# Reordering the hand-off from token routing to the first expert: scatter and padding semaphores, first weight splits, sorted-row loads

A Trainium2 kernel in raw Bass, reviewed for correctness before it was run.

## The reference

~~~python
import math
import jax
import jax.numpy as jnp
from jax import lax
import numpy as np
D_MODEL = 1024
BATCH = 1
SEQ = 128
DEPTH = 1
DEC_BATCH = 1
DEC_SEQ = 256
PAST_LEN = 128
GRID_W = 64
D_SSM = 512
SSM_GROUP = 16
N_SSM_GROUPS = D_SSM // SSM_GROUP
SSM_STATE = 64
N_DIR = 2
D_GMLP = D_MODEL - D_SSM
GMLP_HEADS = 4
GMLP_HEAD_DIM = D_GMLP // GMLP_HEADS
CHUNK = 128
D_MIX = D_SSM + D_GMLP
D_IN = D_SSM + 2 * D_GMLP
N_EXPERTS = 16
N_EXPERT_GROUPS = 4
EXPERTS_PER_GROUP = N_EXPERTS // N_EXPERT_GROUPS
TOP_K = 2
D_EXPERT = 512
N_MOD = 6
EPS = 1e-6
DT_MIN = 1e-3
DT_MAX = 1e-1
kernel_name = "hybrid_s5_gmlp_grouped_moe_diffusion_step"
def _rmsnorm(x, w):
    xf = x.astype(jnp.float32)
    y = xf * lax.rsqrt(jnp.mean(xf * xf, axis=-1, keepdims=True) + EPS)
    return (y * w.astype(jnp.float32)).astype(x.dtype)
def _lin_combine(left, right):
    a_l, b_l = left
    a_r, b_r = right
    return a_r * a_l, a_r * b_l + b_r
def _scan_direction(ug, abar, bbar, cm, s0, reverse):
    L = ug.shape[1]
    bu = jnp.einsum('gnh,blgh->blgn', bbar, ug)
    first = L - 1 if reverse else 0
    last = 0 if reverse else L - 1
    bu = bu.at[:, first].add(abar[None] * s0)
    a = jnp.broadcast_to(abar, bu.shape)
    _, s = lax.associative_scan(_lin_combine, (a, bu), axis=1, reverse=reverse)
    y = jnp.real(jnp.einsum('ghn,blgn->blgh', cm, s))
    return y, s[:, last]
def _ssm_mixer(u, s0, a_re, a_im, log_dt, b_re, b_im, c_re, c_im, d, w_glu):
    bsz, L = u.shape[0], u.shape[1]
    f32 = jnp.float32
    A = lax.complex(a_re.astype(f32), a_im.astype(f32))
    dt = jnp.exp(log_dt.astype(f32))[..., None]
    abar = jnp.exp(A * dt)
    bbar = ((abar - 1.0) / A)[..., None] * lax.complex(b_re.astype(f32), b_im.astype(f32))
    cm = lax.complex(c_re.astype(f32), c_im.astype(f32))
    uf = u.astype(f32)
    ug = uf.reshape(bsz, L, N_SSM_GROUPS, SSM_GROUP).astype(jnp.complex64)
    y_f, s_f = _scan_direction(ug, abar[0], bbar[0], cm[0], s0[:, 0], False)
    y_b, s_b = _scan_direction(ug, abar[1], bbar[1], cm[1], s0[:, 1], True)
    y = (y_f + y_b).reshape(bsz, L, D_SSM) + d.astype(f32) * uf
    y = jax.nn.gelu(y)
    y = y * jax.nn.sigmoid(y @ w_glu.astype(f32))
    st = jnp.stack([s_f, s_b], axis=1)
    return y.astype(u.dtype), jnp.real(st), jnp.imag(st)
def _gmlp_mixer(u, v, ln_w, ln_b, w_s, b_s):
    bsz, L = u.shape[0], u.shape[1]
    vf = v.astype(jnp.float32)
    mu = jnp.mean(vf, axis=-1, keepdims=True)
    var = jnp.mean(jnp.square(vf - mu), axis=-1, keepdims=True)
    vn = ((vf - mu) * lax.rsqrt(var + EPS) * ln_w.astype(jnp.float32) + ln_b.astype(jnp.float32)).astype(u.dtype)
    vc = vn.reshape(bsz, L // CHUNK, CHUNK, GMLP_HEADS, GMLP_HEAD_DIM)
    s = jnp.einsum('hpq,bcqhd->bcphd', w_s, vc) + jnp.transpose(b_s)[None, None, :, :, None]
    return u * s.reshape(bsz, L, D_GMLP)
def _moe(h, router_w, router_b, w_gate, w_up, w_down):
    T = h.shape[0]
    scores = jax.nn.sigmoid((h @ router_w).astype(jnp.float32))
    sel = scores + router_b.astype(jnp.float32)
    grouped = sel.reshape(T, N_EXPERT_GROUPS, EXPERTS_PER_GROUP)
    gscore = lax.top_k(grouped, TOP_K)[0].sum(-1)
    g = jnp.argmax(gscore, axis=-1)
    in_group = jnp.take_along_axis(grouped, g[:, None, None], axis=1)[:, 0]
    _, loc = lax.top_k(in_group, TOP_K)
    expert = g[:, None] * EXPERTS_PER_GROUP + loc
    w = jnp.take_along_axis(scores, expert, axis=1)
    w = w / jnp.sum(w, axis=-1, keepdims=True)
    gates = jnp.sum(jax.nn.one_hot(expert, N_EXPERTS, dtype=jnp.float32) * w[..., None], axis=1)
    hg = jnp.einsum('td,edf->tef', h, w_gate)
    hu = jnp.einsum('td,edf->tef', h, w_up)
    act = jax.nn.silu(hg) * hu * gates[..., None].astype(h.dtype)
    return jnp.einsum('tef,efd->td', act, w_down)
def _layer(x, mod, s0, lp, router_w, router_b):
    shift1, scale1, gate1, shift2, scale2, gate2 = [m[:, None, :] for m in jnp.split(mod, N_MOD, axis=-1)]
    h = _rmsnorm(x, lp['norm1_w']) * (1.0 + scale1) + shift1
    z = h @ lp['w_in']
    u_ssm = z[..., :D_SSM]
    zg = jax.nn.gelu(z[..., D_SSM:])
    u_g, v_g = zg[..., :D_GMLP], zg[..., D_GMLP:]
    y_ssm, st_re, st_im = _ssm_mixer(u_ssm, s0, lp['a_re'], lp['a_im'], lp['log_dt'], lp['b_re'], lp['b_im'],
                                     lp['c_re'], lp['c_im'], lp['d'], lp['w_glu'])
    y_g = _gmlp_mixer(u_g, v_g, lp['ln_w'], lp['ln_b'], lp['w_s'], lp['b_s'])
    x = x + gate1 * (jnp.concatenate([y_ssm, y_g], axis=-1) @ lp['w_out'])
    h2 = _rmsnorm(x, lp['norm2_w']) * (1.0 + scale2) + shift2
    moe_out = _moe(h2.reshape(-1, D_MODEL), router_w, router_b, lp['w_gate'], lp['w_up'], lp['w_down'])
    x = x + gate2 * moe_out.reshape(x.shape)
    return x, st_re, st_im
def setup_inputs(seed: int = 0) -> dict:
    key = jax.random.key(seed)
    ks = jax.random.split(key, 32)
    f32 = jnp.float32
    nrm = lambda k, shape, s: jax.random.normal(k, shape, f32) * s
    n_idx = jnp.arange(SSM_STATE, dtype=f32)
    a_im_base = math.pi * n_idx
    return {
        "x_prompt": nrm(ks[0], (BATCH, SEQ, D_MODEL), 1.0),
        "x_sample": nrm(ks[1], (DEC_BATCH, DEC_SEQ, D_MODEL), 1.0),
        "c": nrm(ks[2], (DEC_BATCH, D_MODEL), 1.0),
        "state_ssm_re": nrm(ks[3], (DEC_BATCH, DEPTH, N_DIR, N_SSM_GROUPS, SSM_STATE), 0.1),
        "state_ssm_im": nrm(ks[4], (DEC_BATCH, DEPTH, N_DIR, N_SSM_GROUPS, SSM_STATE), 0.1),
        "c_ctx": nrm(ks[5], (D_MODEL,), 1.0),
        "norm1_w": 1.0 + nrm(ks[6], (DEPTH, D_MODEL), 0.02),
        "norm2_w": 1.0 + nrm(ks[7], (DEPTH, D_MODEL), 0.02),
        "w_mod": nrm(ks[8], (DEPTH, D_MODEL, N_MOD * D_MODEL), 0.5 * D_MODEL ** -0.5),
        "b_mod": nrm(ks[9], (DEPTH, N_MOD * D_MODEL), 0.02),
        "w_in": nrm(ks[10], (DEPTH, D_MODEL, D_IN), D_MODEL ** -0.5),
        "ssm_a_re": -0.5 + nrm(ks[11], (DEPTH, N_DIR, N_SSM_GROUPS, SSM_STATE), 0.01),
        "ssm_a_im": a_im_base + nrm(ks[12], (DEPTH, N_DIR, N_SSM_GROUPS, SSM_STATE), 0.01),
        "ssm_log_dt": jax.random.uniform(ks[13], (DEPTH, N_DIR, N_SSM_GROUPS), f32, math.log(DT_MIN), math.log(DT_MAX)),
        "ssm_b_re": nrm(ks[14], (DEPTH, N_DIR, N_SSM_GROUPS, SSM_STATE, SSM_GROUP), (0.5 / SSM_GROUP) ** 0.5),
        "ssm_b_im": nrm(ks[15], (DEPTH, N_DIR, N_SSM_GROUPS, SSM_STATE, SSM_GROUP), (0.5 / SSM_GROUP) ** 0.5),
        "ssm_c_re": nrm(ks[16], (DEPTH, N_DIR, N_SSM_GROUPS, SSM_GROUP, SSM_STATE), (0.5 / SSM_STATE) ** 0.5),
        "ssm_c_im": nrm(ks[17], (DEPTH, N_DIR, N_SSM_GROUPS, SSM_GROUP, SSM_STATE), (0.5 / SSM_STATE) ** 0.5),
        "ssm_d": nrm(ks[18], (DEPTH, D_SSM), 1.0),
        "w_glu": nrm(ks[19], (DEPTH, D_SSM, D_SSM), D_SSM ** -0.5),
        "gmlp_ln_w": 1.0 + nrm(ks[20], (DEPTH, D_GMLP), 0.02),
        "gmlp_ln_b": nrm(ks[21], (DEPTH, D_GMLP), 0.02),
        "gmlp_w_s": nrm(ks[22], (DEPTH, GMLP_HEADS, CHUNK, CHUNK), CHUNK ** -0.5),
        "gmlp_b_s": 1.0 + nrm(ks[23], (DEPTH, GMLP_HEADS, CHUNK), 0.02),
        "w_out": nrm(ks[24], (DEPTH, D_MIX, D_MODEL), D_MIX ** -0.5),
        "router_w": nrm(ks[25], (D_MODEL, N_EXPERTS), D_MODEL ** -0.5),
        "router_b": nrm(ks[26], (N_EXPERTS,), 0.01),
        "w_gate": nrm(ks[27], (DEPTH, N_EXPERTS, D_MODEL, D_EXPERT), D_MODEL ** -0.5),
        "w_up": nrm(ks[28], (DEPTH, N_EXPERTS, D_MODEL, D_EXPERT), D_MODEL ** -0.5),
        "w_down": nrm(ks[29], (DEPTH, N_EXPERTS, D_EXPERT, D_MODEL), D_EXPERT ** -0.5),
        "final_norm_w": 1.0 + nrm(ks[30], (D_MODEL,), 0.02),
    }
def reference(x_prompt, x_sample, c, state_ssm_re, state_ssm_im, c_ctx, norm1_w, norm2_w, w_mod, b_mod, w_in,
              ssm_a_re, ssm_a_im, ssm_log_dt, ssm_b_re, ssm_b_im, ssm_c_re, ssm_c_im, ssm_d, w_glu,
              gmlp_ln_w, gmlp_ln_b, gmlp_w_s, gmlp_b_s, w_out, router_w, router_b, w_gate, w_up, w_down,
              final_norm_w):
    f32 = jnp.float32
    bsz_p = x_prompt.shape[0]
    zero_state = lax.complex(jnp.zeros((bsz_p, N_DIR, N_SSM_GROUPS, SSM_STATE), f32),
                             jnp.zeros((bsz_p, N_DIR, N_SSM_GROUPS, SSM_STATE), f32))
    xp = x_prompt
    xs = x_sample
    new_re = []
    new_im = []
    for l in range(DEPTH):
        lp = {
            'norm1_w': norm1_w[l], 'norm2_w': norm2_w[l], 'w_in': w_in[l],
            'a_re': ssm_a_re[l], 'a_im': ssm_a_im[l], 'log_dt': ssm_log_dt[l],
            'b_re': ssm_b_re[l], 'b_im': ssm_b_im[l], 'c_re': ssm_c_re[l], 'c_im': ssm_c_im[l],
            'd': ssm_d[l], 'w_glu': w_glu[l], 'ln_w': gmlp_ln_w[l], 'ln_b': gmlp_ln_b[l],
            'w_s': gmlp_w_s[l], 'b_s': gmlp_b_s[l], 'w_out': w_out[l],
            'w_gate': w_gate[l], 'w_up': w_up[l], 'w_down': w_down[l],
        }
        mod_ctx = jax.nn.silu(c_ctx)[None, :] @ w_mod[l] + b_mod[l]
        xp, st_re, st_im = _layer(xp, mod_ctx, zero_state, lp, router_w, router_b)
        new_re.append(st_re)
        new_im.append(st_im)
        mod_lat = jax.nn.silu(c) @ w_mod[l] + b_mod[l]
        s0 = lax.complex(state_ssm_re[:, l].astype(f32), state_ssm_im[:, l].astype(f32))
        xs, _, _ = _layer(xs, mod_lat, s0, lp, router_w, router_b)
    y_prompt = _rmsnorm(xp, final_norm_w)
    y_sample = _rmsnorm(xs, final_norm_w)
    new_state_ssm_re = jnp.stack(new_re, axis=1)
    new_state_ssm_im = jnp.stack(new_im, axis=1)
    return (y_prompt, y_sample, new_state_ssm_re, new_state_ssm_im)
_drawn_inputs = setup_inputs
def setup_inputs(seed=0):
    import zlib
    import numpy as np
    out = dict(_drawn_inputs(seed))
    spreads = {}
    factors = {'state_ssm_re': 8.0,
     'state_ssm_im': 56.832,
     'norm1_w': 2.888,
     'ssm_a_re': 70.496,
     'ssm_c_re': 3.423,
     'ssm_c_im': 2.979,
     'gmlp_ln_w': 25.217,
     'gmlp_ln_b': 24.249,
     'gmlp_b_s': 21.552,
     'final_norm_w': 7.41,
     'norm2_w': 8.0,
     'router_b': 5.271}
    for name, (base, spread) in spreads.items():
        noise = np.random.default_rng([zlib.crc32(name.encode()), seed]).standard_normal(out[name].shape)
        drawn = base * np.exp(spread * noise) if base else spread * noise
        out[name] = jnp.asarray(drawn.astype(out[name].dtype))
    for name, factor in factors.items():
        out[name] = (out[name] * factor).astype(out[name].dtype)
    return out
~~~

## The kernel before

This version passed the check below.

Parts that the change does not touch are left out, as marked.

~~~python
from contextlib import ExitStack
import concourse.bass as bass
from concourse import mybir
F32 = mybir.dt.float32
F32R = mybir.dt.float32r
I32 = mybir.dt.int32
U32 = mybir.dt.uint32
ALU = mybir.AluOpType
ACT = mybir.ActivationFunctionType
AX = mybir.AxisListType
P = 128
D = 1024
KD = D // P
DS = 512
NT = 3
CH = 4
NC = 97
TOK = NC * CH
T0 = [0, 132, 260]
GP = 16
Q = 2 * GP
ROWS = 98
LAT = 33
HEADS = 4
NE = 16
DE = 512
PAIRS = 2 * NT * P
SORTED = PAIRS + P
UNIT = 4096
EPS = 1e-6
PI = 3.141592653589793
BIG = 1.0e30
# ... lines 33 to 41 left out
def build(nc, io):
    ctx = ExitStack()
    with ctx:
        sems = {}
        def S(name):
            if name not in sems:
                sems[name] = ctx.enter_context(nc.semaphore(name))
            return sems[name]
        arena = ctx.enter_context(nc.sbuf_tensor("arena", [P, 9 * UNIT + 16128], F32))
        arena_base = nc.sbuf_base - (9 * UNIT + 16128) * 4
        n_i = ctx.enter_context(nc.sbuf_tensor("n_i", [P, NE], I32))
        off_i = ctx.enter_context(nc.sbuf_tensor("off_i", [P, NE], I32))
        pos_u = ctx.enter_context(nc.sbuf_tensor("pos_u", [P, 8], U32))
        wts = ctx.enter_context(nc.sbuf_tensor("wts", [P, 8], F32))
        psum = ctx.enter_context(nc.psum_tensor("psum", [P, 8, 512], F32))
# ... lines 57 to 71 left out
        F = 9 * UNIT
        X = view(F, NT, D)
        h1T = view(F + 3072, KD, TOK)
        yT = h1T
        U = view(F + 6176, GP, NC)
        L = view(F + 7728, GP, P)
# ... lines 78 to 82 left out
        BT = view(slot(7), 2, Q, 16)
        Bb = view(slot(7) + 1024, 2, Q, 16)
        Cbd = view(slot(8) + 2048, 2, Q, 32)
        CA = view(slot(3), 2, Q, P)
        BB = [view(slot(5), Q, P), view(slot(2), Q, P)]
        rawB = arena[0:64, slot(6):slot(6) + 2048]
        rawC = arena[0:64, F + 7728:F + 7728 + 2048]
        CT = view(F + 9776, 2, Q, 16)
# ... lines 91 to 93 left out
        V = view(slot(5), 2 * ROWS, 32)
# ... lines 95 to 106 left out
        g2rows = view(slot(0), 2, D)
        h2 = view(slot(6), NT, D)
        h2T = view(F + 3072, KD, NT * P)
        hsr = view(slot(7), 6, D)
# ... lines 111 to 121 left out
        def overlay(name, off, *dims):
            return nc.alloc_sbuf_tensor_at(name, [P, *dims], F32, offset=arena_base + 4 * off)
        raw = {"gate": overlay("gate_raw", slot(0), KD, DE), "up": overlay("up_raw", slot(1), KD, DE),
               "down": overlay("down_raw", slot(2), 4, D)}
        hTs = overlay("sorted_rows", F + 3072, KD, SORTED)
        wsplit = {"gate": split_pair("gate", slot(3), KD, DE), "up": split_pair("up", slot(5), KD, DE),
                  "down": split_pair("down", slot(7), 4, D)}
        xs = split_pair("x", F + 10240, KD, P)
# ... lines 130 to 176 left out
        hsd = nc.dram_tensor("sorted_tokens", (SORTED, D), F32, kind="Internal").ap()
        modd = nc.dram_tensor("modulation_rows", (6, 2, D), F32, kind="Internal").ap()
        ysd = nc.dram_tensor("sorted_outputs", (SORTED, D), F32, kind="Internal").ap()
# ... lines 180 to 191 left out
        RING = 2
        NPRE = 13
# ... lines 194 to 225 left out
        def _(sp):
# ... lines 227 to 232 left out
            for i, name in enumerate(("ssm_b_re", "ssm_b_im")):
                sp.dma_start(rawB[32 * i:32 * i + 32, :],
                             io[name][0].rearrange("d (g t) n h -> (d g) (t n h)", t=2)).then_inc(S("b_in"), 16)
            prologue_unit(1)
            for i, name in enumerate(("ssm_c_re", "ssm_c_im")):
                for g in range(2):
                    sp.dma_start(rawC[32 * i:32 * i + 32, :].rearrange("q (h t n) -> q t h n", h=16, t=2)[:, g],
                                 io[name][0].rearrange("d (g t) h n -> (d g) t h n", t=2)[:, g]
                                 ).then_inc(S("c_in"), 16)
            for i in range(2, 7):
                prologue_unit(i)
            sp.wait_ge(S("params_done"), 1)
            sp.dma_start(wglu, io["w_glu"][0].rearrange("(k p) n -> p k n", p=P)).then_inc(S("wglu_in"), 16)
            sp.dma_start(lnw, io["gmlp_ln_w"][0].partition_broadcast(P)).then_inc(S("ln_in"), 16)
            sp.dma_start(lnb, io["gmlp_ln_b"][0].partition_broadcast(P)).then_inc(S("ln_in"), 16)
            sp.dma_start(bsr, io["gmlp_b_s"][0].partition_broadcast(P)).then_inc(S("ln_in"), 16)
            sp.wait_ge(S("bt_ready"), 16)
            sp.dma_start(wsraw, io["gmlp_w_s"][0].rearrange("h p q -> p h q")).then_inc(S("ws_in"), 16)
            prologue_unit(7)
            prologue_unit(8)
            sp.wait_ge(S("v_ready"), 16)
            for h in range(2):
                sp.dma_start(wout[h], w_out[:, :, h * 512:h * 512 + 512]).then_inc(S("wout_in"), 16)
            for i in range(9, 15):
                prologue_unit(i)
            def load(name, e):
                w = {"gate": wg, "up": wu, "down": wd}[name]
                c = raw[name].shape[1] // 2
                for half in range(2):
                    if not isinstance(e, int) or e > 0:
                        sp.wait_ge(S(f"{name}_lo"), (e - 1) * 2 + half + 1)
                    k = slice(half * c, (half + 1) * c)
                    src = w[:, e, k, :] if isinstance(e, int) else \
                        w[:, bass.ds(e, 1), k, :].rearrange("p o k n -> p (o k) n")
                    sp.dma_start(raw[name][:, k, :], src).then_inc(S(f"{name}_in{half}"), 16)
            sp.wait_ge(S("y_ready"), 4)
            sp.wait_ge(S("modd_in2"), 16)
            sp.dma_start(g1rows.rearrange("p a b -> p (a b)"),
                         modd[2].rearrange("s d -> (s d)").partition_broadcast(P)).then_inc(S("g1_in"), 16)
            sp.wait_ge(S("yt_done"), 4)
            sp.dma_start(n2rows, io["norm2_w"][0].partition_broadcast(P)).then_inc(S("n2_in"), 16)
            for i, m in enumerate((4, 3)):
                sp.wait_ge(S(f"modd_in{m}"), 16)
                sp.dma_start(abrows[:, i].rearrange("p a b -> p (a b)"),
                             modd[m].rearrange("s d -> (s d)").partition_broadcast(P)).then_inc(S("ab_in"), 16)
            sp.wait_ge(S("unit_used"), 15)
            sp.wait_ge(S("modd_in5"), 16)
            for name in ("gate", "up", "down"):
                load(name, 0)
            load("gate", 1)
            for t in range(6):
                if t == 0:
                    sp.wait_ge(S("tok_sent"), 16 * 7)
                sp.dma_start(hsr[:, t, :], hsd[t * P:(t + 1) * P, :]).then_inc(S(f"hs_in{t}"), 16)
            with sp.Fori(1, NE - 1) as e:
                load("up", e)
                load("down", e)
                load("gate", e + 1)
            load("up", NE - 1)
            load("down", NE - 1)
            sp.wait_ge(S("gate_lo"), 2 * NE)
            sp.dma_start(g2rows.rearrange("p a b -> p (a b)"),
                         modd[5].rearrange("s d -> (s d)").partition_broadcast(P)).then_inc(S("g2_in"), 16)
            sp.wait_ge(S("up_lo"), 2 * NE)
            sp.dma_start(fnw, io["final_norm_w"].partition_broadcast(P)).then_inc(S("fnw_in"), 16)
            sp.wait_ge(S("states_copied"), 1)
            for ri, name in enumerate(("out_re", "out_im")):
                dst = io[name].rearrange("a b d (g t) n -> (a b d g) (t n)", t=2)
                sp.dma_start(dst, statesT[32 * ri:32 * ri + 32, :]).then_inc(S("out_done"), 16)
            for t in range(NT):
                sp.wait_ge(S("final_done"), t + 1)
                dst = io["out_p"][0] if t == 0 else io["out_s"][0, (t - 1) * P:t * P, :]
                sp.dma_start(dst, X[:, t, :]).then_inc(S("out_done"), 16)
            sp.wait_ge(S("out_done"), 16 * 5)
        @block.tensor
        def _(pe):
            mm, tr = nc.tensor.matmul, nc.tensor.transpose
            pe.wait_ge(S("ident_ready"), 1)
            pe.wait_ge(S("vec_in"), 5 * 16)
            pe.wait_ge(S("d_in"), 4 * 16)
            tr(bank[7][:, 0:96], vrows[0:96, :], ident[0:96, 0:96]).then_inc(S("vec_ready"), 1)
            pe.wait_ge(S("a_in"), 4 * 16)
            tr(bank[6][:, 0:P], arow[:, :], ident[:, :])
            pe.wait_ge(S("adt_done"), 1)
            tr(bank[6][:, P:P + 64], adrow[0:64, :], ident[0:64, 0:64]).then_inc(S("acol_ready"), 1)
            def unit_wait(i):
                pe.wait_ge(S(f"unit_in{i % RING}"), 16 * (i // RING + 1))
                return view(slot(i % RING), KD, 512)
            def modulation(i, b, bias):
                w = unit_wait(i)
                out = bank[b][0:2, :]
                for k in range(KD):
                    last = mm(out, sil[:, k, :], w[:, k, :], start=(k == 0), stop=(k == KD - 1 and not bias))
                if bias:
                    last.then_inc(S("unit_used"), 1)
                    for kk in range(4):
                        c = 32 + 4 * units[i][1] + kk
                        last = mm(out[:, kk * P:(kk + 1) * P], vecT[:, c:c + 1].broadcast_to([P, 2]), ident[:, :],
                                  start=False, stop=(kk == 3))
                return last
            pe.wait_ge(S("sil_ready"), 1)
            pe.wait_ge(S("small_copied"), 1)
            modulation(0, 4, False).then_inc(S("unit_used"), 1)
            modulation(1, 7, False).then_inc(S("unit_used"), 1)
# ... lines 337 to 474 left out
            for n in range(6):
                t, h = divmod(n, 2)
                pe.wait_ge(S("h2_done"), t + 1)
                if n >= 4:
                    pe.wait_ge(S("h2t_copied"), n - 3)
                for kk in range(4):
                    k = 4 * h + kk
                    last = tr(bank[n % 4][:, kk * P:(kk + 1) * P], h2[:, t, k * P:(k + 1) * P], ident[:, :])
                last.then_inc(S("h2t_ready"), 1)
            pe.wait_ge(S("h2t_copied"), 6)
# ... lines 485 to 518 left out
            def one_pass(p, e):
                f, i = fam(p), nth(p, e)
                pe.wait_ge(S(f"x_lo_{f}"), i + 1)
                for k in range(KD):
                    if p == 0 and k % 4 == 0:
                        pe.wait_ge(S("gate_lo"), e * 2 + k // 4 + 1)
                    last = split_product(bank[0][:, :], xs, wsplit["gate"], k, slice(0, DE), k == 0, k == KD - 1)
                last.then_inc(S(f"gate_done_{f}"), 1)
                for k in range(KD):
                    if p == 0 and k % 4 == 0:
                        pe.wait_ge(S("up_lo"), e * 2 + k // 4 + 1)
                    last = split_product(bank[1][:, :], xs, wsplit["up"], k, slice(0, DE), k == 0, k == KD - 1)
                last.then_inc(S(f"up_done_{f}"), 1)
                for half in range(2):
# ... lines 533 to 565 left out
        def _(act):
            A = nc.scalar.activation
# ... lines 568 to 629 left out
            for t in range(NT):
                act.wait_ge(S("zv_ready") if t < 2 else S("unit_used"), t + 1 if t < 2 else 7)
                A(vn[:, t, :], bank[(7, 4, 5)[t]][:, :], ACT.Gelu_apprx_tanh).then_inc(S("vg_done"), 1)
            def ln_root():
                act.wait_ge(S("ln_var"), 1)
                A(st[:, 16:19], st[:, 12:15], ACT.Sqrt, bias=epsc[:, 0:1]).then_inc(S("ln_root"), 1)
            for i in range(8):
                m = (2, 4, 3, 5)[i // 2]
                c = (i // 2) % 3 * D + (i % 2) * 512
                if i == 6:
                    act.wait_ge(S("modd_in2"), 16)
                if i == NPRE - 7:
                    ln_root()
                act.wait_ge(S("mrow_ready"), i + 1)
                A(mrow[:, c:c + 512], bank[i % 2][0:2, :], ACT.Copy).then_inc(S("mrow_done"), 1)
                if i % 2 == 1:
                    act.wait_ge(S("mrow_done"), i + 5)
                    act.dma_start(modd[m], mrow[:, c - 512:c + 512]).then_inc(S(f"modd_in{m}"), 16)
            act.wait_ge(S("spatial_ready"), 3)
            for b in range(4):
                act.wait_ge(S("y_ready"), b + 1)
                for t in range(CH):
                    A(gT[32 * b:32 * b + 32, :, :].rearrange("p c (j t) -> p t c j", t=CH)[:, t, :, :],
                      bank[b][32 * t:32 * t + 32, 0:4 * NC].rearrange("p (c j) -> p c j", c=4),
                      ACT.Gelu_apprx_tanh).then_inc(S("g_done"), 1)
            for c in range(4):
                act.wait_ge(S("glu_ready"), c + 1)
                A(sgm[:, c, :], bank[c][:, 0:TOK], ACT.Sigmoid).then_inc(S("sgm_done"), 1)
            for t in range(NT):
                act.wait_ge(S("x1_done"), 2 * t + 2)
                a(A(h2[:, t, :], X[:, t, :], ACT.Square, accum_out=st[:, t:t + 1]))
                a.settle()
                A(st[:, 3 + t:4 + t], st[:, t:t + 1], ACT.Sqrt, bias=epsc[:, 0:1],
                  scale=1.0 / D).then_inc(S("root2_done"), 1)
            for n in range(6):
                act.wait_ge(S("h2t_ready"), n + 1)
                t, h = divmod(n, 2)
                A(h2T[:, 4 * h:4 * h + 4, t * P:(t + 1) * P], bank[n % 4][:, :].rearrange("p (a b) -> p a b", a=4),
                  ACT.Copy).then_inc(S("h2t_copied"), 1)
            act.wait_ge(S("logits_ready"), 1)
            A(r1.rearrange("p a b -> p (a b)"), bank[4][:, 0:NT * NE], ACT.Exp, scale=-1.0).then_inc(S("exp_done"), 1)
            def split_hi(name, e, halves=(0, 1)):
                c = raw[name].shape[1] // 2
                for half in halves:
                    act.wait_ge(S(f"{name}_in{half}"), (e + 1) * 16)
                    A(wsplit[name][0][:, half * c:(half + 1) * c, :], raw[name][:, half * c:(half + 1) * c, :],
                      ACT.Copy).then_inc(S(f"{name}_hi"), 1)
            act.wait_ge(S("y_ready"), 4)
            split_hi("gate", 0)
            act.wait_ge(S("tok_sent"), 16 * 7)
            act.wait_ge(S("routed"), 1)
            split_hi("up", 0)
            for n in range(0, 12, 2):
                act.wait_ge(S("hs_ready"), n + 1)
                t, h = divmod(n, 2)
                A(hTs[:, 4 * h:4 * h + 4, t * P:(t + 1) * P], bank[n % 4][:, :].rearrange("p (a b) -> p a b", a=4),
                  ACT.Copy).then_inc(S("hs_copied_a"), 1)
            act.wait_ge(S("int_done"), 1)
            for f in ("first", "more"):
                act.sem_inc(S(f"evac_a_{f}"), 1)
                act.sem_inc(S(f"written_{f}"), 16)
            act.wait_ge(S("pad_done"), 1)
            act.wait_ge(S("hs_copied_v"), 6)
            def stage_x(p, e, start):
                A(xs[0][:, :, :], hTs[:, :, bass.ds(start + P * p, P)], ACT.Copy).then_inc(S(f"x_hi_{fam(p)}"), 1)
            def silu(p, e):
                f = fam(p)
                act.wait_ge(S(f"gate_done_{f}"), nth(p, e) + 1)
                A(sg[:, :], bank[0][:, :], ACT.Silu).then_inc(S(f"silu_done_{f}"), 1)
            def hidden_hi(p, e):
                f, i = fam(p), nth(p, e)
                for half in range(2):
                    act.wait_ge(S(f"tr_done_{f}"), i * 2 + half + 1)
                    A(hs[0][:, 2 * half:2 * half + 2, :],
                      bank[2 + half][:, 0:2 * P].rearrange("p (a b) -> p a b", a=2),
                      ACT.Copy).then_inc(S(f"h_hi_{f}"), 1)
            def evacuate(p, e, start):
                f, i = fam(p), nth(p, e)
                act.wait_ge(S(f"down_done_{f}"), i + 2)
                A(ystage[:, 0:512], bank[4][:, :], ACT.Copy).then_inc(S(f"evac_a_{f}"), 1)
                act.wait_ge(S(f"evac_a_{f}"), i + 2)
                act.wait_ge(S(f"evac_v_{f}"), i + 2)
                act.dma_start(ysd[bass.ds(start + P * p, P), :], ystage[:, :]).then_inc(S(f"written_{f}"), 16)
            def skipped(f):
                act.sem_inc(S(f"evac_a_{f}"), 1)
                act.sem_inc(S(f"written_{f}"), 16)
                act.sem_inc(S(f"x_hi_{f}"), 1)
                act.sem_inc(S(f"silu_done_{f}"), 1)
                act.sem_inc(S(f"h_hi_{f}"), 2)
            def expert(e, more):
                n = act.value_load(n_i[0:1, bass.ds(e, 1)], min_val=0, max_val=NT * P)
                start = act.value_load(off_i[0:1, bass.ds(e, 1)], min_val=0, max_val=PAIRS)
                A(warm[:, :], epsc[:, :], ACT.Silu)
                silu(0, e)
                def next_x(p):
                    act.wait_ge(S(f"up_done_{fam(p)}"), nth(p, e) + 1)
                    nxt = act.value_load(off_i[0:1, bass.ds(e + 1, 1)], min_val=0, max_val=PAIRS)
                    stage_x(0, e + 1, nxt)
                def last_pass(p, start):
                    if more:
                        split_hi("gate", e + 1)
                    hidden_hi(p, e)
                    if more:
                        next_x(p)
                        split_hi("up", e + 1)
                    evacuate(p, e, start)
                with act.If(n > P):
                    hidden_hi(0, e)
                    s1 = act.value_load(off_i[0:1, bass.ds(e, 1)], min_val=0, max_val=PAIRS - P)
                    stage_x(1, e, s1)
                    evacuate(0, e, start)
                    silu(1, e)
                    with act.If(n > 2 * P):
                        hidden_hi(1, e)
                        s2 = act.value_load(off_i[0:1, bass.ds(e, 1)], min_val=0, max_val=PAIRS - 2 * P)
                        stage_x(2, e, s2)
                        evacuate(1, e, s1)
# ... lines 747 to 756 left out
                if more:
                    split_hi("down", e + 1)
            first = act.value_load(off_i[0:1, 0:1], min_val=0, max_val=PAIRS)
            stage_x(0, 0, first)
            split_hi("down", 0)
# ... lines 762 to 771 left out
        def _(dve):
            V_ = nc.vector
# ... lines 774 to 973 left out
            for t in range(NT):
                dve.wait_ge(S("root2_done"), t + 1)
                v(V_.reciprocal(st[:, 6 + t:7 + t], st[:, 3 + t:4 + t]))
                v(stt(h2[:, t, :], X[:, t, :], st[:, 6 + t:7 + t], abrows[:, 0, min(t, 1), :], ALU.mult, ALU.mult))
                tt(h2[:, t, :], h2[:, t, :], abrows[:, 1, min(t, 1), :], ALU.add).then_inc(S("h2_done"), 1)
            flat = "p a b -> p (a b)"
            row16 = desc[:, :].unsqueeze(1).broadcast_to([P, NT, NE])
# ... lines 981 to 992 left out
            d(tt(g2, g1, g3, ALU.min))
            v(tt(g1, g1, g3, ALU.max))
            v(tt(g2, g2, g4, ALU.max))
            v(tt(g1, g1, g2, ALU.add))
            def first_max(o, x, n, prio, scratch):
                v(V_.tensor_reduce(q1[:, 0:NT], x, AX.X, ALU.max))
                v(tt(scratch, x, q1[:, 0:NT].unsqueeze(2).broadcast_to([P, NT, n]), ALU.is_equal))
                v(tt(scratch, scratch, prio, ALU.mult))
                v(V_.tensor_reduce(q1[:, 0:NT], scratch, AX.X, ALU.max))
                v(tt(o, scratch, q1[:, 0:NT].unsqueeze(2).broadcast_to([P, NT, n]), ALU.is_equal))
            first_max(g3, g1, 4, row4, g2)
            v(ts(g3, g3, BIG, -BIG, ALU.mult, ALU.add))
            v(tt(r1.rearrange("p t (g e) -> p (t g) e", e=4), sel.rearrange("p t (g e) -> p (t g) e", e=4),
                 g3.rearrange(flat).unsqueeze(2).broadcast_to([P, 12, 4]), ALU.add))
            first_max(oh1, r1, NE, row16, r2)
            v(stt(r1, oh1, -BIG, r1, ALU.mult, ALU.add))
            first_max(oh2, r1, NE, row16, r2)
            tt(mk, oh1, oh2, ALU.add).then_inc(S("mk_done"), 1)
            v(tt(r1, sig, oh1, ALU.mult))
            v(V_.tensor_reduce(q1[:, 0:NT], r1, AX.X, ALU.add))
            v(tt(r1, sig, oh2, ALU.mult))
            v(V_.tensor_reduce(q2[:, 0:NT], r1, AX.X, ALU.add))
            v(tt(q3[:, 0:NT], q1[:, 0:NT], q2[:, 0:NT], ALU.add))
            v(V_.reciprocal(st[:, 24:27], q3[:, 0:NT]))
            d(tt(wts[:, 0:3], q1[:, 0:NT], st[:, 24:27], ALU.mult))
            d(tt(wts[:, 3:6], q2[:, 0:NT], st[:, 24:27], ALU.mult))
            dve.wait_ge(S("ranks_ready"), 1)
            cnt, inc = r2[:, 0, :], r2[:, 1, :]
            v(cp(cnt, bank[5][:, 48:64]))
            v(V_.tensor_tensor_scan(inc, ones[:, 0:NE], cnt, 0.0, ALU.mult, ALU.add))
            v(tt(inc, inc, cnt, ALU.subtract))
            d(cp(n_i[:, :], cnt))
            v(cp(off_i[:, :], inc))
            dve.sem_inc(S("int_done"), 1)
            v(tt(r1, bank[5][:, 0:NT * NE].rearrange("p (t e) -> p t e", t=NT),
                 inc.unsqueeze(1).broadcast_to([P, NT, NE]), ALU.add))
            for o, c in ((oh1, 0), (oh2, 3)):
                v(tt(o, o, r1, ALU.mult))
                v(V_.tensor_reduce(q1[:, 0:NT], o, AX.X, ALU.add))
                v(cp(pos_u[:, c:c + 3], q1[:, 0:NT]))
            dve.sem_inc(S("routed"), 1)
            def split_lo(name, e, halves=(0, 1)):
                c = raw[name].shape[1] // 2
                for half in halves:
                    dve.wait_ge(S(f"{name}_hi"), e * 2 + half + 1)
                    k = slice(half * c, (half + 1) * c)
                    tt(wsplit[name][1][:, k, :], raw[name][:, k, :], wsplit[name][0][:, k, :].bitcast(F32),
                       ALU.subtract).then_inc(S(f"{name}_lo"), 1)
            split_lo("gate", 0)
            split_lo("up", 0)
            for n in range(1, 12, 2):
                dve.wait_ge(S("hs_ready"), n + 1)
                t, h = divmod(n, 2)
                cp(hTs[:, 4 * h:4 * h + 4, t * P:(t + 1) * P],
                   bank[n % 4][:, :].rearrange("p (a b) -> p a b", a=4)).then_inc(S("hs_copied_v"), 1)
            for f in ("first", "more"):
                dve.sem_inc(S(f"evac_v_{f}"), 1)
            def stage_x(p, e, start):
                dve.wait_ge(S(f"x_hi_{fam(p)}"), nth(p, e) + 1)
                tt(xs[1][:, :, :], hTs[:, :, bass.ds(start + P * p, P)], xs[0][:, :, :].bitcast(F32),
                   ALU.subtract).then_inc(S(f"x_lo_{fam(p)}"), 1)
            def hidden_values(p, e):
                f, i = fam(p), nth(p, e)
                dve.wait_ge(S(f"silu_done_{f}"), i + 1)
                for x, count in before(p, e):
                    dve.wait_ge(S(f"written_{x}"), count * 16)
                dve.wait_ge(S(f"up_done_{f}"), i + 1)
                for half in range(2):
                    c = slice(half * DE // 2, half * DE // 2 + DE // 2)
                    tt(hidden[:, c], sg[:, c], bank[1][:, c], ALU.mult).then_inc(S(f"mul_done_{f}"), 1)
                for half in range(2):
                    dve.wait_ge(S(f"h_hi_{f}"), i * 2 + half + 1)
                    tt(hs[1][:, 2 * half:2 * half + 2, :],
                       bank[2 + half][:, 0:2 * P].rearrange("p (a b) -> p a b", a=2),
                       hs[0][:, 2 * half:2 * half + 2, :].bitcast(F32), ALU.subtract).then_inc(S(f"h_lo_{f}"), 1)
            def evacuate(p, e):
                dve.wait_ge(S(f"down_done_{fam(p)}"), nth(p, e) + 2)
                cp(ystage[:, 512:D], bank[5][:, :]).then_inc(S(f"evac_v_{fam(p)}"), 1)
            def skipped(f):
                dve.sem_inc(S(f"evac_v_{f}"), 1)
                dve.sem_inc(S(f"x_lo_{f}"), 1)
                dve.sem_inc(S(f"mul_done_{f}"), 2)
                dve.sem_inc(S(f"h_lo_{f}"), 2)
            def expert(e, more):
                n = dve.value_load(n_i[0:1, bass.ds(e, 1)], min_val=0, max_val=NT * P)
                def next_x():
                    nxt = dve.value_load(off_i[0:1, bass.ds(e + 1, 1)], min_val=0, max_val=PAIRS)
                    stage_x(0, e + 1, nxt)
                def last_pass(p):
                    if more:
                        split_lo("gate", e + 1, (0,))
                    hidden_values(p, e)
                    if more:
                        split_lo("gate", e + 1, (1,))
                        next_x()
                        split_lo("up", e + 1)
                    evacuate(p, e)
                with dve.If(n > P):
                    hidden_values(0, e)
                    s1 = dve.value_load(off_i[0:1, bass.ds(e, 1)], min_val=0, max_val=PAIRS - P)
                    stage_x(1, e, s1)
                    evacuate(0, e)
                    with dve.If(n > 2 * P):
                        hidden_values(1, e)
                        s2 = dve.value_load(off_i[0:1, bass.ds(e, 1)], min_val=0, max_val=PAIRS - 2 * P)
                        stage_x(2, e, s2)
                        evacuate(1, e)
                        last_pass(2)
                    with dve.Else():
                        last_pass(1)
                        dve.wait_ge(S("evac_v_more"), e * 2 + 2)
                        skipped("more")
                with dve.Else():
                    last_pass(0)
                    skipped("more")
                    skipped("more")
                if more:
                    split_lo("down", e + 1)
            first = dve.value_load(off_i[0:1, 0:1], min_val=0, max_val=PAIRS)
            stage_x(0, 0, first)
            split_lo("down", 0)
            with dve.Fori(0, NE - 1) as e:
                expert(e, True)
            expert(NE - 1, False)
            dve.wait_ge(S("g2_in"), 16)
            for t in range(NT):
                dve.wait_ge(S(f"picked_in{t}"), 32)
                y0, y1 = picked[:, t, 0, :], picked[:, t, 1, :]
                v(ts(y0, y0, wts[:, t:t + 1], None, ALU.mult))
                v(stt(y0, y1, wts[:, 3 + t:4 + t], y0, ALU.mult, ALU.add))
                v(tt(y0, y0, g2rows[:, min(t, 1), :], ALU.mult))
                tt(X[:, t, :], X[:, t, :], y0, ALU.add).then_inc(S("x2_done"), 1)
            dve.wait_ge(S("fnw_in"), 16)
            for t in range(NT):
                dve.wait_ge(S("root3_done"), t + 1)
                v(V_.reciprocal(st[:, 6 + t:7 + t], st[:, 3 + t:4 + t]))
                stt(X[:, t, :], X[:, t, :], st[:, 6 + t:7 + t], fnw[:, :], ALU.mult,
                    ALU.mult).then_inc(S("final_done"), 1)
        @block.gpsimd
        def _(pool):
            G = nc.gpsimd
            p = Steps(pool, S("pool_own"))
            def w(ins):
                p(ins)
                p.settle()
            for i in range(2):
                pool.dma_start(dtr[32 * i:32 * i + 32, 0:2],
                               io["ssm_log_dt"][0].rearrange("d (g t) -> (d g) t", t=2)).then_inc(S("dt_in"), 16)
            for i, name in enumerate(("ssm_a_re", "ssm_a_im", "state_ssm_re", "state_ssm_im")):
                src = io[name][0] if i < 2 else io[name][0, 0]
                pool.dma_start(arow[32 * i:32 * i + 32, :],
                               src.rearrange("d (g t) n -> (d g) (t n)", t=2)).then_inc(S("a_in"), 16)
            w(G.memset(ident[:, :], 0.0))
            G.affine_select(out=ident[:, :], in_=ident[:, :], compare_op=ALU.not_equal, fill=1.0, base=0,
                            pattern=[[-1, P]], channel_multiplier=1).then_inc(S("ident_ready"), 1)
            for t in range(CH):
                pool.dma_start(vrows[80:96, 32 * t:32 * t + 32],
                               io["ssm_d"][0].rearrange("(g h) -> g h", h=32)).then_inc(S("d_in"), 16)
            p(G.memset(BB[0], 0.0))
            p(G.memset(BB[1], 0.0))
            p(G.memset(Cbd, 0.0))
            w(G.memset(CA, 0.0))
            pool.sem_inc(S("zeros_done"), 1)
            G.memset(h1T[:, :, P:T0[1]], 0.0).then_inc(S("gap_done"), 1)
            pool.wait_ge(S("x_in"), 48)
            pool.wait_ge(S("v_init"), 1)
            for s in range(32):
                f, b = s, ROWS + LAT - 1 - s
                prev = V[:, f:b + 1:b - f, :].rearrange("p d (i g) -> p d i g", i=2)
                f, b = s + 1, ROWS + LAT - 2 - s
                nxt = V[:, f:b + 1:b - f, :].rearrange("p d (i g) -> p d i g", i=2)
                p(G.tensor_tensor(pt1, prev, Tre, ALU.mult))
                w(G.tensor_tensor(pt2[:, :, ::-1, :], prev, Tim, ALU.mult))
                w(G.tensor_tensor(nxt, nxt, pt1, ALU.add))
                last = G.tensor_tensor(nxt, nxt, pt2, ALU.add)
                if s < 31:
                    w(last)
            last.then_inc(S("ctx_states"), 1)
            pool.wait_ge(S("yg_done"), 3)
            pool.dma_start(router_w, io["router_w"].rearrange("(k p) n -> p k n", p=P)).then_inc(S("rw_in"), 16)
            pool.dma_start(rbrow, io["router_b"].partition_broadcast(P)).then_inc(S("rw_in"), 16)
            p(G.memset(ones[:, :], 1.0))
            w(G.memset(tri[:, :], 1.0))
            p(G.affine_select(out=tri[:, :], in_=tri[:, :], compare_op=ALU.is_gt, fill=0.0, base=0,
                              pattern=[[1, P]], channel_multiplier=-1))
            w(G.iota(desc_i, [[-1, NE]], base=NE, channel_multiplier=0))
            G.tensor_copy(desc[:, :], desc_i).then_inc(S("tri_done"), 1)
            pool.wait_ge(S("rw_in"), 32)
            pool.wait_ge(S("n2_in"), 16)
            pool.wait_ge(S("ab_in"), 32)
            w(G.tensor_scalar(abrows[:, 0], abrows[:, 0], 1.0, None, ALU.add))
            G.tensor_tensor(abrows[:, 0], abrows[:, 0], n2rows[:, :].unsqueeze(1).broadcast_to([P, 2, D]),
                            ALU.mult).then_inc(S("a2_done"), 1)
            pool.wait_ge(S("routed"), 1)
            for k in range(2):
                for t in range(NT):
                    pool.indirect_dma_start(
                        out=hsd, out_offset=bass.IndirectOffsetOnAxis(ap=pos_u[:, 3 * k + t:3 * k + t + 1], axis=0),
                        in_=h2[:, t, :], in_offset=None).then_inc(S("tok_sent"), 16)
            pool.dma_start(ysd[PAIRS:SORTED, :], h2[:, 0, :]).then_inc(S("tok_sent"), 16)
            G.memset(hTs[:, :, PAIRS:SORTED], 0.0).then_inc(S("pad_done"), 1)
            for x, count in before(0, NE):
                pool.wait_ge(S(f"written_{x}"), 16 * count)
            for t in range(NT):
                for k in range(2):
                    pool.indirect_dma_start(
                        out=picked[:, t, k, :], out_offset=None, in_=ysd,
                        in_offset=bass.IndirectOffsetOnAxis(ap=pos_u[:, 3 * k + t:3 * k + t + 1], axis=0)
                    ).then_inc(S(f"picked_in{t}"), 16)
IN_NAMES = ["x_prompt", "x_sample", "c", "state_ssm_re", "state_ssm_im", "c_ctx", "norm1_w", "norm2_w", "w_mod",
            "b_mod", "w_in", "ssm_a_re", "ssm_a_im", "ssm_log_dt", "ssm_b_re", "ssm_b_im", "ssm_c_re", "ssm_c_im",
            "ssm_d", "w_glu", "gmlp_ln_w", "gmlp_ln_b", "gmlp_w_s", "gmlp_b_s", "w_out", "router_w", "router_b",
            "w_gate", "w_up", "w_down", "final_norm_w"]
OUTS = [("out_p", (1, 128, 1024)), ("out_s", (1, 256, 1024)), ("out_re", (1, 1, 2, 32, 64)),
        ("out_im", (1, 1, 2, 32, 64))]
def kernel(**inputs):
    import concourse.bacc as bacc
    import numpy as np
    from concourse.bass_utils import run_bass_kernel_spmd
    nc = bacc.Bacc("TRN2", target_bir_lowering=False, num_devices=1)
    arrays, io = {}, {}
    for name in IN_NAMES:
        a = np.ascontiguousarray(inputs[name])
        arrays[f"in_{name}"] = a
        io[name] = nc.dram_tensor(f"in_{name}", a.shape, mybir.dt.from_np(a.dtype), kind="ExternalInput").ap()
    for name, shape in OUTS:
        io[name] = nc.dram_tensor(name, shape, F32, kind="ExternalOutput").ap()
    build(nc, io)
    r = run_bass_kernel_spmd(nc, [arrays], core_ids=[0])
    return tuple(r.results[0][name] for name, _ in OUTS)
~~~

## The change

The change shortens the path from routing to the first expert matmul. The padding rows of `ysd` get their own semaphore and are sent as soon as the first `h2` tile exists, so the sorted rows wait for only the six scatters. ScalarE rounds the first `up` weights while routing is still running. VectorE defers the low half of that split until the first token tile is staged, and SP loads the sorted rows ahead of expert 1's gate weights.

~~~diff
--- before.py
+++ after.py
@@ -278,13 +278,13 @@
             sp.wait_ge(S("unit_used"), 15)
             sp.wait_ge(S("modd_in5"), 16)
             for name in ("gate", "up", "down"):
                 load(name, 0)
-            load("gate", 1)
             for t in range(6):
                 if t == 0:
-                    sp.wait_ge(S("tok_sent"), 16 * 7)
+                    sp.wait_ge(S("tok_sent"), 16 * 6)
                 sp.dma_start(hsr[:, t, :], hsd[t * P:(t + 1) * P, :]).then_inc(S(f"hs_in{t}"), 16)
+            load("gate", 1)
             with sp.Fori(1, NE - 1) as e:
                 load("up", e)
                 load("down", e)
                 load("gate", e + 1)
@@ -675,10 +675,8 @@
                     A(wsplit[name][0][:, half * c:(half + 1) * c, :], raw[name][:, half * c:(half + 1) * c, :],
                       ACT.Copy).then_inc(S(f"{name}_hi"), 1)
             act.wait_ge(S("y_ready"), 4)
             split_hi("gate", 0)
-            act.wait_ge(S("tok_sent"), 16 * 7)
-            act.wait_ge(S("routed"), 1)
             split_hi("up", 0)
             for n in range(0, 12, 2):
                 act.wait_ge(S("hs_ready"), n + 1)
                 t, h = divmod(n, 2)
@@ -688,8 +686,9 @@
             for f in ("first", "more"):
                 act.sem_inc(S(f"evac_a_{f}"), 1)
                 act.sem_inc(S(f"written_{f}"), 16)
             act.wait_ge(S("pad_done"), 1)
+            act.wait_ge(S("pad_sent"), 16)
             act.wait_ge(S("hs_copied_v"), 6)
             def stage_x(p, e, start):
                 A(xs[0][:, :, :], hTs[:, :, bass.ds(start + P * p, P)], ACT.Copy).then_inc(S(f"x_hi_{fam(p)}"), 1)
             def silu(p, e):
@@ -1038,9 +1037,8 @@
                     k = slice(half * c, (half + 1) * c)
                     tt(wsplit[name][1][:, k, :], raw[name][:, k, :], wsplit[name][0][:, k, :].bitcast(F32),
                        ALU.subtract).then_inc(S(f"{name}_lo"), 1)
             split_lo("gate", 0)
-            split_lo("up", 0)
             for n in range(1, 12, 2):
                 dve.wait_ge(S("hs_ready"), n + 1)
                 t, h = divmod(n, 2)
                 cp(hTs[:, 4 * h:4 * h + 4, t * P:(t + 1) * P],
@@ -1109,8 +1107,11 @@
                 if more:
                     split_lo("down", e + 1)
             first = dve.value_load(off_i[0:1, 0:1], min_val=0, max_val=PAIRS)
             stage_x(0, 0, first)
+            dve.wait_ge(S("tok_sent"), 16 * 6)
+            dve.wait_ge(S("pad_sent"), 16)
+            split_lo("up", 0)
             split_lo("down", 0)
             with dve.Fori(0, NE - 1) as e:
                 expert(e, True)
             expert(NE - 1, False)
@@ -1182,15 +1183,16 @@
             pool.wait_ge(S("ab_in"), 32)
             w(G.tensor_scalar(abrows[:, 0], abrows[:, 0], 1.0, None, ALU.add))
             G.tensor_tensor(abrows[:, 0], abrows[:, 0], n2rows[:, :].unsqueeze(1).broadcast_to([P, 2, D]),
                             ALU.mult).then_inc(S("a2_done"), 1)
+            pool.wait_ge(S("h2_done"), 1)
+            pool.dma_start(ysd[PAIRS:SORTED, :], h2[:, 0, :]).then_inc(S("pad_sent"), 16)
             pool.wait_ge(S("routed"), 1)
             for k in range(2):
                 for t in range(NT):
                     pool.indirect_dma_start(
                         out=hsd, out_offset=bass.IndirectOffsetOnAxis(ap=pos_u[:, 3 * k + t:3 * k + t + 1], axis=0),
                         in_=h2[:, t, :], in_offset=None).then_inc(S("tok_sent"), 16)
-            pool.dma_start(ysd[PAIRS:SORTED, :], h2[:, 0, :]).then_inc(S("tok_sent"), 16)
             G.memset(hTs[:, :, PAIRS:SORTED], 0.0).then_inc(S("pad_done"), 1)
             for x, count in before(0, NE):
                 pool.wait_ge(S(f"written_{x}"), 16 * count)
             for t in range(NT):
~~~

## The check

The check is the build for the chip, then a run in the instruction-level simulator with its race detector on. The run must end, and the outputs must be finite and agree with the reference within bounds. The ways it can end:

A. it passes
B. a data race: two accesses to the same memory (SBUF, PSUM or DRAM) that nothing orders, a PSUM bank conflict among them
C. a semaphore race: a wait that different increments can meet, or an increment or clear that is not ordered with a wait and can change what the wait sees
D. deadlock or hang: instructions wait on each other for ever, whether the build finds the cycle, the simulator stops, or the run times out
E. NaN or inf turns up in an output or on the way
F. wrong values: finite, but they differ from the reference by more than the check allows
G. a read of memory that was never written or still holds another tile's data, or an access out of bounds
H. the build refuses the kernel: no space, an operand or instruction that the hardware rules do not allow, or a check of the builder such as low-precision accumulation
I. the chip stops the program with an error

## The review, before the run

**`h2` against the low half of `up` (highest risk).** `h2 = view(slot(6), NT, D)` shares slot 6 with the second half of the pair at `slot(5)`. One half is KD·DE = 4096 words, exactly one slot, so the high half fills slot 5 and the low half fills slot 6.
- The late readers of `h2` are six scatters and the padding DMA.
- VectorE now waits for `tok_sent` at 16 * 6 and `pad_sent` at 16 directly before `split_lo("up", 0)`, which covers all seven.
- PE's transposes of `h2` precede the logits, `exp_done` and routing.

**High half of `up`, now written before routing ends.** ScalarE writes slot 5 without `tok_sent` or `routed`.
- PE's reads of V (196·32 = 6272 words from slot 5) end before `y_ready`, which ScalarE has waited for, and VectorE's copies from V into `fin` come before `x1_done`, which it has waited for too.
- If `abrows` or `g1rows` lie there, their last reads come before `h2_done` 3 and `x1_done`. ScalarE is past `h2t_ready` 6 and `logits_ready`.
- The only danger is routing scratch (`sel`, `r1`, `oh1`, `tri` and so on) in slot 5; those views are not shown. Pool writes `tri`, `ones` and `router_w` after `yg_done` alone, with no wait for V's readers, so those are unlikely to lie in slot 5. VectorE's own scratch cannot be settled the same way. This place deserves the least trust.

**`tok_sent` and `pad_sent`.** Six indirect DMAs give 96, and both visible waits ask for 96, the total, so no partial completion can satisfy them. `pad_sent` has one producer and reaches 16. No visible wait for 16 * 7 remains.

**Padding DMA.** It reads `h2[:, 0, :]` after `h2_done` 1, which VectorE raises on the last write of that tile. Pool has already raised `a2_done`, which that tile needs, so there is no cycle. An expert's 128-row store can spill into rows 768 to 895 of `ysd`. ScalarE waits for `pad_sent` before any such store, and Pool's final gather follows through `written_*`.

**Sorted rows.** SP reads `hsd` after all six scatters, which wrote 6·128 = 768 rows; it reads exactly those. Loading `hsr` into slots 7 and 8 no longer follows `gate_lo`, but `tok_sent` already implies `routed`, so older users of those slots are done.

**`hTs` and PSUM banks 0–3.** ScalarE's copies are still ordered through SP's wait, `hs_in`, PE and `hs_ready`. Even-numbered banks are read by ScalarE and odd ones by VectorE, as before. PE writes bank 0 for expert 0 only after `x_lo_first`, which VectorE raises after its own copies; the paired `x_hi` follows ScalarE's copies. Bank 1 follows in PE order.

**Deadlock.**
- `load("gate", 1)` waits for `gate_lo` 1 and 2, raised before VectorE's copies.
- `load("up", 1)` waits for `up_lo`, raised after `stage_x`. That needs `x_hi_first`, and ScalarE gives it after `pad_done`, `pad_sent` and `hs_copied_v` 6.
- None of these waits on a later SP load. PE's gate product needs only `x_lo_first` and `gate_lo`, and its up product then waits for `up_lo`.

**Reuse in the first trip.** `raw["up"]` is reloaded after `up_lo`. The high half for expert 1 is rewritten after `up_done_first`, which follows PE's wait on `up_lo` 2. `split_hi("down", 0)` takes slot 7 after `hs_ready` 11, when `hsr` tiles 0–3 have been read. The low half takes slot 8 after `hs_ready` 12.

**Integers and numerics.** ScalarE's `value_load` reads still follow `int_done`. No arithmetic, shape or dtype changes.

A 0.82, B 0.10, C 0.02, D 0.02, E 0.01, F 0.01, G 0.01, H 0.005, I 0.005

Forecast: A

## The result

The version passed the check.

## Which parts matter

Each of these was run through the same check:

- the change without its part at lines 282 to 287 (from `load("gate", 1)`) of the kernel before: deadlocked ("DeadlockException: Deadlock detected! / simulate(): machine quiescent with 49 timeline(s) still parked — deadlock: /   core 0 I-1030: parked on DeviceAcquire { device: Engine { engine: PE, component: WAIT_STAGE }, role: OTHER, parts: DeviceParts { mask: 65535, mode: 0 } }")
- the change without its part at lines 679 to 680 (from `act.wait_ge(S("tok_sent"), 16 * 7)`) of the kernel before: deadlocked ("DeadlockException: Deadlock detected! / simulate(): machine quiescent with 17 timeline(s) still parked — deadlock: /   core 0 I-1051: parked on DeviceAcquire { device: Engine { engine: PE, component: WAIT_STAGE }, role: OTHER, parts: DeviceParts { mask: 65535, mode: 0 } }")
- the change without its part at lines 1186 to 1192 (from `pool.wait_ge(S("routed"), 1)`) of the kernel before: failed with a semaphore race ("SemaphoreRace: SP (I-129) waits for semaphore $128 tok_sent >= 96, which can be met by Pool (I-3878) (incremented it to 16), Pool (I-3881) (incremented it to 32), Pool (I-3884) (incremented it to 48), Pool (I-3887) (incremented it to 64), Pool (I-3890) (incremented it to 80), Pool (I-3893) (incremented it to 96) and also by Pool (I-3881) (incremented it to 32), Pool (I-3884) (incremented it to 48), Pool (I-3887) (incremented it to 64), Pool (I-3890) (incremented it to 80), Pool (I-3893) (incremented it to 96), Pool (I-3894) (incremented it to 112): on ha")

## Why

**The two counts match what is posted.** After the change `tok_sent` has one kind of producer: six `indirect_dma_start` calls, each with `.then_inc(S("tok_sent"), 16)`, so it ends at 96. Both printed waits, `sp.wait_ge(S("tok_sent"), 16 * 6)` and the same on VectorE, ask for that total. No smaller subset of the six can meet a wait for the whole sum. `pad_sent` has one DMA and reaches 16.

Three runs show that these edits stand or fall together.
- With SP's part left out, SP still asks for `16 * 7`, that is 112, before it loads `hsr`. Pool's six scatters stop at 96, because the seventh increment has moved to `pad_sent`. SP never sends the sorted rows, and the later work that needs them cannot start. The tool reported a deadlock and names a parked PE timeline, which fits a downstream victim.
- With ScalarE's two old waits kept, ScalarE stops at 112 between `split_hi("gate", 0)` and `split_hi("up", 0)`. Its bank copies and `x_hi_first` come later in its program, so PE and VectorE cannot go on. That run deadlocked too.
- With Pool's part left out, the padding DMA is a seventh producer of `tok_sent`. SP's wait for 96 can then be met by the six scatters, or by five of them and the padding. The tool reported a semaphore race in those terms. The same variant would also leave `pad_sent` at 0; the race was reported first, so that stall was not seen.

**Slot 6.** `h2` lies at `slot(6)`, and the low half of the pair at `slot(5)` covers it if each half is one `UNIT`, as the sizes imply. Before, ScalarE's wait for `16 * 7` came ahead of `split_hi("up", 0)`, and `up_hi` carried that guard to VectorE. The change removes the guard. VectorE therefore moves `split_lo("up", 0)` behind `stage_x(0, 0, first)` and two explicit waits. Left at its old place, it could have written slot 6 while the scatters read `h2`; not run.

By the code, those two waits look already implied at the new place. `x_hi_first` comes from ScalarE after `pad_sent`, and the row copies follow from SP's wait. Whether either explicit wait is needed was not run.

**The padding DMA.** It no longer waits for `routed`, so it needs its own guard on its source: `pool.wait_ge(S("h2_done"), 1)`. VectorE raises that on the last write of tile 0. Without it, the DMA could read `h2[:, 0, :]` while ScalarE or VectorE still writes it; not run. Its target rows, 768 to 895 of `ysd`, can be overwritten by an expert's 128-row store. ScalarE waits for `pad_sent` before any store.

**Slot 5.** ScalarE may now write the high half of `up` before routing ends. The pass with the race detector on is the evidence that routing scratch does not conflict there in this run; the left-out views were not needed for that.

**No cycle.** `load("gate", 1)` needs `gate_lo` 1 and 2, which VectorE raises before its bank copies. `load("up", 1)` needs `up_lo`, which no longer comes early, but no step leading to it waits for a later SP load.

The runs do not show how much time is saved, nor what each of the early split, the deferred split and the later `gate` load adds.

## On a chip

The pass covers one set of routing counts in a simulator that raises `tok_sent` in whole steps of 16; by the Trainium skill's "DMA: Bandwidth & Descriptors" a chip DMA's semaphore climbs as its engines finish, and only the full count means that all data has landed. Both waits ask for the full 96, so the code keeps to that rule, but no chip run or timing is shown.

## The review in hindsight

The forecast was right. The deciding step was "Six indirect DMAs give 96, and both visible waits ask for 96, the total, so no partial completion can satisfy them", together with "No visible wait for 16 * 7 remains". The three runs with parts left out bear out exactly these two sentences: an old wait for 112 deadlocks, and a seventh producer on `tok_sent` makes the wait for 96 a semaphore race.

The tracing of slot 6 was the other needed step, since the removed ScalarE wait had also guarded VectorE's low half through `up_hi`. The review credits the two new VectorE waits and does not add that `stage_x` seems to imply both already; this does not alter the conclusion. The place it trusted least, routing scratch in slot 5, rested on views left out above, and the pass settles it for this run. No real flaw shows.

## What to carry to other kernels

When a DMA is moved off a shared semaphore, check every wait on the old one in the same edit, and which of the waiting engines still need the moved DMA: here a wait left at the old total deadlocked, and a producer left behind turned the lowered wait into a semaphore race. Keep waits on a semaphore shared by DMAs in flight at the full sum of its producers. When a wait is deleted from one engine, list what it also guarded for other engines through later semaphores, such as a buffer that a follow-on write reuses, and find the line that guards it now.
